# A change to a kernel

A Trainium2 kernel in Tile. Each change is traced through the code before it is run; then its result is given, and at the end why.

## The inputs

From the reference program:

~~~python
D_MODEL = 1024
BATCH = 1
SEQ = 512
DEPTH = 2
HG_HEADS = 4
HG_DK = 128
HG_DV = 128
HG_CHUNK = 64
HG_QK = HG_HEADS * HG_DK
HG_W = HG_HEADS * HG_DV
SG_GROUPS = 4
SG_CHUNK = 128
SG_W = 512
SG_GW = SG_W // SG_GROUPS
AT_QHEADS = 8
AT_KVHEADS = 2
AT_HD = 64
AT_WINDOW = 128
AT_BLOCK = 128
AT_W = AT_QHEADS * AT_HD
AT_KVW = AT_KVHEADS * AT_HD
ROPE_THETA = 10000.0
N_BRANCH = 3
EPS = 1e-6
N_IN = 3 * HG_QK + 2 * HG_W + 3 * SG_W + 2 * AT_W + 2 * AT_KVW + N_BRANCH * D_MODEL
kernel_name = 'hybrid_hgrn2_gmlp_swa_gated_block'
_drawn_inputs = setup_inputs
def setup_inputs(seed: int = 0) -> dict:
    key = jax.random.key(seed)
    ks = jax.random.split(key, 16)
    f32 = jnp.float32
    nrm = lambda k, shape, scale: jax.random.normal(k, shape, f32) * scale
    return {
        'x': jax.random.normal(ks[0], (BATCH, SEQ, D_MODEL), f32),
        'w_in': nrm(ks[1], (DEPTH, D_MODEL, N_IN), D_MODEL ** -0.5),
        'norm_gain': 1.0 + nrm(ks[2], (DEPTH, D_MODEL), 0.02),
        'lb_logits': nrm(ks[3], (DEPTH, 2 * HG_QK), 1.0),
        'hg_norm_gain': 1.0 + nrm(ks[4], (DEPTH, HG_HEADS, HG_DV), 0.02),
        'sg_ln_gain': 1.0 + nrm(ks[5], (DEPTH, SG_W), 0.02),
        'sg_ln_bias': nrm(ks[6], (DEPTH, SG_W), 0.02),
        'w_spatial': nrm(ks[7], (DEPTH, SG_GROUPS, SG_CHUNK, SG_CHUNK), SG_CHUNK ** -0.5),
        'b_spatial': 1.0 + nrm(ks[8], (DEPTH, SG_GROUPS, SG_CHUNK), 0.02),
        'q_norm_gain': 1.0 + nrm(ks[9], (DEPTH, AT_HD), 0.02),
        'k_norm_gain': 1.0 + nrm(ks[10], (DEPTH, AT_HD), 0.02),
        'sink_logits': nrm(ks[11], (DEPTH, AT_QHEADS), 0.5),
        'w_branch_a': nrm(ks[12], (DEPTH, HG_W, D_MODEL), HG_W ** -0.5),
        'w_branch_b': nrm(ks[13], (DEPTH, SG_W, D_MODEL), SG_W ** -0.5),
        'w_branch_c': nrm(ks[14], (DEPTH, AT_W, D_MODEL), AT_W ** -0.5),
        'w_out': nrm(ks[15], (DEPTH, D_MODEL, D_MODEL), D_MODEL ** -0.5),
    }
def setup_inputs(seed=0):
    import zlib
    import numpy as np
    out = dict(_drawn_inputs(seed))
    spreads = {}
    factors = {'hg_norm_gain': 6.476,
     'sg_ln_gain': 8.0,
     'sg_ln_bias': 8.0,
     'b_spatial': 8.0,
     'q_norm_gain': 8.0,
     'k_norm_gain': 8.0,
     'sink_logits': 8.0}
    for name, (base, spread) in spreads.items():
        noise = np.random.default_rng([zlib.crc32(name.encode()), seed]).standard_normal(out[name].shape)
        drawn = base * np.exp(spread * noise) if base else spread * noise
        out[name] = __import__('jax').numpy.asarray(drawn.astype(out[name].dtype))
    for name, factor in factors.items():
        out[name] = (out[name] * factor).astype(out[name].dtype)
    return out
~~~

## The kernel

This version passes the check below.

~~~python
import numpy as np
import concourse.bass as bass
from concourse import mybir
from concourse.masks import make_identity
F32 = mybir.dt.float32
F32R = mybir.dt.float32r
I32 = mybir.dt.int32
AF = mybir.ActivationFunctionType
ALU = mybir.AluOpType
AX = mybir.AxisListType.X
PSUM = bass.MemoryType.PSUM
P = 128
D = 1024
T = 512
L = 2
NT = T // P
KT = D // P
H = 4
EPS = 1e-6
NEG = -3.0e38
GC1 = 0.044715
GC2 = 2.0 * 0.7978845608028654
C_QA, C_FF, C_FB, C_IA, C_ZA = 0, 512, 1024, 1536, 2048
C_UB, C_VB, C_ZB = 2560, 3072, 3584
C_QC, C_KV, C_ZC = 4096, 4608, 4864
C_GA, C_GB, C_GC = 5376, 6400, 7424
R_LNG, R_LNB, R_BS, R_GQ, R_GQS, R_GK, R_GKS, R_SINK, R_LEN = 0, 512, 1024, 1536, 1600, 1664, 1728, 1792, 1800
V_LB, V_HG, V_LEN = 0, 16, 24
def weight_plan():
    plan = []
    def nat(c):
        plan.append(("n", c, 0))
        plan.append(("n", c, 1))
    for c in (C_QC, C_QC + 256):
        nat(c)
    for g in range(2):
        plan.append(("z", g))
    nat(C_KV)
    for g in range(2, 4):
        plan.append(("z", g))
    for c in (C_IA, C_IA + 256):
        nat(c)
    for h in range(H):
        for c in (C_QA, C_FF, C_FB, C_ZA):
            plan.append(("t", c + P * h))
    for br, cg in ((2, C_GC), (0, C_GA), (1, C_GB)):
        if br == 0:
            nat(C_VB)
            nat(C_VB + 256)
            for g in range(4):
                plan.append(("t", C_UB + P * g))
                plan.append(("t", C_ZB + P * g))
        for j in range(KT):
            plan.append(("t", cg + P * j))
            if j % 2 == 0:
                plan.append(("b", br, j))
    for u in range(4):
        plan.append(("o", u, 0))
        plan.append(("o", u, 1))
    return plan
PLAN = weight_plan()
NW = len(PLAN)
def pack_weights(w_in, wa, wb, wc, wo):
    out = np.empty((L * NW, P, 1024), w_in.dtype)
    for l in range(L):
        wi = w_in[l].reshape(KT, P, -1)
        wcp = wc[l].reshape(2, 4, 64, D).transpose(1, 0, 2, 3)
        br = [w.reshape(4, P, D) for w in (wa[l], wb[l], wcp)]
        w2 = wo[l].reshape(KT, P, D)
        for i, it in enumerate(PLAN):
            if it[0] == "t":
                blk = wi[:, :, it[1] : it[1] + P]
            elif it[0] == "z":
                g = C_ZC + it[1] * 64
                blk = np.concatenate([wi[:, :, g : g + 64], wi[:, :, g + 256 : g + 320]], axis=2)
            elif it[0] == "n":
                blk = wi[4 * it[2] : 4 * it[2] + 4, :, it[1] : it[1] + 256]
            elif it[0] == "b":
                w = br[it[1]]
                j = it[2]
                blk = np.concatenate([w[:, :, j * P : (j + 1) * P], w[:, :, (j + 1) * P : (j + 2) * P]], axis=0)
            else:
                blk = w2[4 * it[2] : 4 * it[2] + 4, :, it[1] * 256 : it[1] * 256 + 256]
            out[l * NW + i] = blk.transpose(1, 0, 2).reshape(P, 1024)
    return out
def custom(tile, off, dims):
    a = tile[:]
    return bass.AP(a.tensor, a.offset + off, [list(a.ap[0])] + [list(d) for d in dims])
def hybrid_kernel(tc, x, wpk, brow, gainb, pvec, wsp, trig, amask, imask, out):
    nc = tc.nc
    from contextlib import ExitStack
    with ExitStack() as es:
        cp = es.enter_context(tc.tile_pool(name="const", bufs=1))
        wp = es.enter_context(tc.tile_pool(name="wts", bufs=4))
        sb = es.enter_context(tc.tile_pool(name="work", bufs=2))
        pp = es.enter_context(tc.tile_pool(name="psum", bufs=3, space=PSUM))
        dp = es.enter_context(tc.tile_pool(name="spill", bufs=1, space=bass.MemoryType.DRAM))
        build(nc, tc, cp, wp, sb, pp, dp, x, wpk, brow, gainb, pvec, wsp, trig, amask, imask, out)
N_RAW, N_HI, N_LO = 4, 4, 4
N_M4, N_T2, N_PM, N_PS = 19, 8, 3, 5
def build(nc, tc, cp, wp, sb, pp, dp, x, wpk, brow, gainb, pvec, wsp, trig, amask, imask, out):
    V, S, G, E = nc.vector, nc.scalar, nc.gpsimd, nc.tensor
    cnt = [0]
    def nm(s):
        cnt[0] += 1
        return f"{s}_{cnt[0]}"
    def m4(shape=(P, 1024), dt=F32):
        return sb.tile(list(shape), dt, name=nm("m4"), tag="m4", bufs=N_M4)
    def t2(shape=(P, 512), dt=F32):
        return sb.tile(list(shape), dt, name=nm("t2"), tag="t2", bufs=N_T2)
    def small(n):
        return sb.tile([P, n], F32, name=nm("sm"), tag="small", bufs=24)
    def ps_main(shape=(P, 512)):
        return pp.tile(list(shape), F32, name=nm("pm"), tag="pm", bufs=N_PM)
    def ps_side(shape=(P, 512), dt=F32):
        return pp.tile(list(shape), dt, name=nm("ps"), tag="ps", bufs=N_PS)
    wstate = {"loaded": 0, "conv": 0}
    raws, his, los = {}, {}, {}
    def w_load_to(i):
        while wstate["loaded"] < min(i, L * NW):
            k = wstate["loaded"]
            t = wp.tile([P, 1024], F32, name=nm("wr"), tag="wr", bufs=N_RAW)
            pin(nc.sync.dma_start(t, wpk[k]))
            raws[k] = t
            wstate["loaded"] += 1
    def w_conv_to(i, order=None):
        while wstate["conv"] < min(i, L * NW):
            k = wstate["conv"]
            w_load_to(k + 1)
            r = raws.pop(k)
            hi = wp.tile([P, 1024], F32R, name=nm("wh"), tag="wh", bufs=N_HI)
            lo = wp.tile([P, 1024], F32R, name=nm("wl"), tag="wl", bufs=N_LO)
            split(r, hi, lo, order)
            his[k], los[k] = hi, lo
            wstate["conv"] += 1
    def split(src, hi_dst, lo_dst, order=None):
        a = S.copy(hi_dst, src)
        b = V.tensor_tensor(lo_dst, src, hi_dst.bitcast(F32), ALU.subtract)
        if order is not None:
            order(a)
            order(b)
    pin = tc.keep_in_program_order
    wi = [0]
    def w_next():
        i = wi[0]
        wi[0] += 1
        w_conv_to(i + 1)
        return his[i], los[i]
    def w_ahead(n):
        w_conv_to(wi[0] + n)
        w_load_to(wi[0] + n + N_RAW)
    def x_tile(src, tb):
        t = m4()
        pin(nc.sync.dma_start(t, src[tb * P : (tb + 1) * P, :]))
        return t
    def load_gain(l):
        t = m4()
        pin(nc.sync.dma_start(t, gainb[l].partition_broadcast(P)))
        return t
    xt = [x_tile(x, 0)]
    w_load_to(1)
    gain = load_gain(0)
    w_load_to(2)
    xt += [x_tile(x, tb) for tb in range(1, NT)]
    x1 = dp.tile([T, D], F32, name="x1")
    touch = small(1)
    V.memset(touch, 0.0)
    S.activation(touch, touch, AF.Sigmoid)
    ident = cp.tile([P, P], F32, name="ident")
    make_identity(nc, ident)
    identr = cp.tile([P, P], F32R, name="identr")
    V.tensor_copy(identr, ident)
    warm = ps_side()
    for _ in range(32):
        E.matmul(warm[:, :P], ident, ident, start=True, stop=True)
    def rstd(ss, n, scale, eng):
        v, y, a = small(n), small(n), small(n)
        eng.tensor_scalar(v, ss, scale, EPS, ALU.mult, ALU.add)
        eng.tensor_scalar(y.bitcast(I32), v.bitcast(I32), -0.5, float(0x5F3759DF), ALU.mult, ALU.add)
        eng.tensor_scalar_mul(v, v, -0.5)
        for _ in range(3):
            eng.tensor_tensor(a, y, y, ALU.mult)
            eng.tensor_tensor(a, a, v, ALU.mult)
            eng.scalar_tensor_tensor(y, a, 1.5, y, ALU.add, ALU.mult)
        return y
    def rope_row(l):
        rr = cp.tile([P, R_LEN - R_GQ], F32, name=nm("rr"), tag="rr", bufs=1)
        pin(nc.sync.dma_start(rr, brow[l, R_GQ:].partition_broadcast(P)))
        return rr
    def rope_tables(rr):
        tabs = cp.tile([P, 4, NT, 64], F32, name=nm("tabs"), tag="tabs", bufs=1)
        for i, sc in enumerate((0.125, 0.125, 1.0, 1.0)):
            gb = rr[:, 64 * i : 64 * i + 64].unsqueeze(1).broadcast_to((P, NT, 64))
            pin(V.scalar_tensor_tensor(tabs[:, i], trg[:, i % 2], sc, gb, ALU.mult, ALU.mult))
        return tabs
    def gate_consts(l, eng):
        br = cp.tile([P, R_GQ], F32, name=nm("br"), tag="br", bufs=1)
        eng.dma_start(br, brow[l, :R_GQ].partition_broadcast(P))
        ws = cp.tile([P, 4, P], F32, name=nm("ws"), tag="ws", bufs=1)
        eng.dma_start(ws, wsp[l])
        return br, ws
    class Prelude:
        def __init__(self, gain):
            self.gain = gain
            self.xs = {}
            self.r = {}
            self.hth = sb.tile([P, KT, T], F32R, name=nm("hth"), tag="hth", bufs=1)
            self.htl = sb.tile([P, KT, T], F32R, name=nm("htl"), tag="htl", bufs=1)
        def stats(self, tbs, eng, order=None):
            n = len(tbs)
            ss = small(n)
            for i, tb in enumerate(tbs):
                self.xs[tb] = m4()
                a = S.activation(self.xs[tb], xt[tb], AF.Square, accum_out=ss[:, i : i + 1])
                if order is not None:
                    order(a)
            r = rstd(ss, n, 1.0 / D, eng)
            for i, tb in enumerate(tbs):
                self.r[tb] = r[:, i : i + 1]
        def scale(self, tbs):
            for tb in tbs:
                V.scalar_tensor_tensor(self.xs[tb], xt[tb], self.r[tb], self.gain, ALU.mult, ALU.mult)
        def turn(self, tb, order=None):
            for half in range(2):
                pt = ps_side((P, 4, P))
                for k in range(4):
                    kk = half * 4 + k
                    E.transpose(pt[:, k, :], self.xs[tb][:, kk * P : (kk + 1) * P], ident)
                ks, ts = slice(4 * half, 4 * half + 4), slice(tb * P, (tb + 1) * P)
                split(pt, self.hth[:, ks, ts], self.htl[:, ks, ts], order)
    pre = Prelude(gain)
    pre.stats([0], V, pin)
    w_conv_to(1, pin)
    pre.scale([0])
    w_conv_to(2, pin)
    pre.stats([1], V, pin)
    pre.turn(0, pin)
    pre.scale([1])
    w_conv_to(3, pin)
    pre.turn(1, pin)
    w_conv_to(4, pin)
    pre.stats([2, 3], V, pin)
    trg = cp.tile([P, 2, NT, 64], F32, name="trg")
    pin(nc.sync.dma_start(trg, trig))
    rr = rope_row(0)
    w_load_to(N_RAW)
    am = cp.tile([P, 3 * P], F32, name="am")
    nc.sync.dma_start(am, amask)
    im = cp.tile([P, 5, 32], I32, name="im")
    nc.sync.dma_start(im, imask)
    pvc = cp.tile([P, V_LEN], F32, name="pvc")
    nc.sync.dma_start(pvc, pvec)
    lb = cp.tile([P, L, 8], F32, name="lb")
    oml = cp.tile([P, L, 8], F32, name="oml")
    def lower_bounds():
        lg = pvc[:, V_LB : V_LB + 16].rearrange("p (l c) -> p l c", l=L)
        mx = small(8)
        V.tensor_tensor(mx, lg[:, 0, :], lg[:, 1, :], ALU.max)
        ex = cp.tile([P, L, 8], F32, name="ex")
        for l in range(L):
            V.tensor_tensor(ex[:, l, :], lg[:, l, :], mx, ALU.subtract)
        S.activation(ex, ex, AF.Exp)
        den = small(8)
        V.tensor_tensor(den, ex[:, 0, :], ex[:, 1, :], ALU.add)
        rden = small(8)
        V.reciprocal(rden, den)
        for l in range(L):
            V.tensor_tensor(ex[:, l, :], ex[:, l, :], rden, ALU.mult)
        V.tensor_tensor(lb[:, 0, :], ex[:, 0, :], ex[:, 0, :], ALU.subtract)
        cs = small(8)
        V.tensor_tensor(cs, ex[:, 0, :], ex[:, 1, :], ALU.add)
        V.tensor_tensor(lb[:, 1, :], cs, ex[:, 0, :], ALU.subtract)
        V.tensor_scalar_max(lb, lb, 0.0)
        V.tensor_scalar(oml, lb, -1.0, 1.0, ALU.mult, ALU.add)
    def nat_pair(units, hth, htl, pair, mid=None):
        po = ps_main((P, 2, 256))
        for k in range(2):
            if k == 1 and mid is not None:
                mid()
            tb = 2 * pair + k
            n = 0
            for kt in range(8):
                wh, wl = units[kt // 4]
                o = (kt % 4) * 256
                lh = hth(kt, tb)
                ll = htl(kt, tb)
                for a, b in ((lh, wh), (ll, wh), (lh, wl)):
                    E.matmul(po[:, k, :], a, b[:, o : o + 256], start=n == 0, stop=n == 23)
                    n += 1
        return po
    def t_block(wh, wl, o, mvh, mvl, nk, mid=None):
        po = ps_main()
        n = 0
        for kt in range(nk):
            if kt == nk // 2 and mid is not None:
                mid()
            a = wh[:, o + kt * P : o + (kt + 1) * P]
            b = wl[:, o + kt * P : o + (kt + 1) * P]
            for s, m in ((a, mvh(kt)), (a, mvl(kt)), (b, mvh(kt))):
                E.matmul(po, s, m, start=n == 0, stop=n == 3 * nk - 1)
                n += 1
        return po
    sides = []
    credit = [0.0]
    turn = [0]
    WIDTH = 2
    def step(waiting):
        act = [g for g in sides[:WIDTH] if g not in waiting]
        if not act:
            return None
        turn[0] += 1
        g = act[turn[0] % len(act)]
        try:
            c = next(g)
        except StopIteration:
            sides.remove(g)
            return 0.0
        if c is None:
            waiting.append(g)
            return 0.0
        return c
    def advance(us):
        credit[0] += us
        waiting = []
        while sides and credit[0] > 0:
            c = step(waiting)
            if c is None:
                break
            credit[0] -= c
        credit[0] = min(credit[0], 2.0 * us if sides else 0.0)
    def flush(upto=()):
        while sides and (not upto or any(u in sides for u in upto)):
            step([])
        credit[0] = min(credit[0], 0.0)
    for l in range(L):
        hth, htl = pre.hth, pre.htl
        hg = pvc[:, V_HG + 4 * l : V_HG + 4 * l + 4]
        def hnat(t):
            return lambda kt, tb: t[:, kt, tb * P : (tb + 1) * P]
        def htok(t):
            return lambda kt: t[:, kt, :]
        hN = (hnat(hth), hnat(htl))
        hT = (htok(hth), htok(htl))
        def yget(ts):
            return lambda kt: ts[kt // 2][:, kt % 2, :]
        def ytiles():
            return [m4((P, 2, T), F32R) for _ in range(2)], [m4((P, 2, T), F32R) for _ in range(2)]
        def between(us, extra):
            if extra is not None:
                extra()
            advance(us)
        def nat_units(handlers, us, mids=()):
            n = len(handlers)
            u = []
            for pair in range(2):
                for i in range(n):
                    if pair == 0:
                        u.append((w_next(), w_next()))
                    extra = mids[i] if pair == 0 and i < len(mids) else None
                    po = nat_pair(u[i], *hN, pair, lambda: between(us, extra))
                    if pair == 1:
                        w_ahead(i + 1)
                    handlers[i](pair, po)
                    advance(us)
        def main_t():
            po = t_block(*w_next(), 0, *hT, KT, lambda: advance(2.6))
            w_ahead(1)
            return po
        qt = [None] * NT
        ktt = []
        vC = t2((P, NT, P))
        def norm_rope(src, nh, it, pair):
            w = 2 * nh * 64
            s4 = src.rearrange("p b (h d) -> p b h d", d=64)
            sq, a, b = t2(), t2(), t2()
            S.activation(sq[:, :w].rearrange("p (b n) -> p b n", b=2), src, AF.Square)
            a4 = a[:, :w].rearrange("p (b h d) -> p b h d", b=2, d=64)
            b4 = b[:, :w].rearrange("p (b h d) -> p b h d", b=2, d=64)
            tC = tabs[0][:, it, 2 * pair : 2 * pair + 2, :].unsqueeze(2).broadcast_to((P, 2, nh, 64))
            tS = tabs[0][:, it + 1, 2 * pair : 2 * pair + 2, :].unsqueeze(2).broadcast_to((P, 2, nh, 64))
            V.tensor_tensor(a4, s4, tC, ALU.mult)
            V.tensor_tensor(b4[:, :, :, 0:32], s4[:, :, :, 32:64], tS[:, :, :, 0:32], ALU.mult)
            V.tensor_tensor(b4[:, :, :, 32:64], s4[:, :, :, 0:32], tS[:, :, :, 32:64], ALU.mult)
            ss = small(2 * nh)
            V.tensor_reduce(ss, sq[:, :w].rearrange("p (h d) -> p h d", d=64), AX, ALU.add)
            V.tensor_tensor(a[:, :w], a[:, :w], b[:, :w], ALU.add)
            r = rstd(ss, 2 * nh, 1.0 / 64, V)
            return a[:, :w].rearrange("p (h d) -> p h d", d=64), r.unsqueeze(2).broadcast_to((P, 2 * nh, 64))
        def rope_q(u, pair, po):
            q8, r = norm_rope(po, 4, 0, pair)
            yield 3.0
            yield None
            V.tensor_tensor(q8, q8, r, ALU.mult)
            qn = m4((P, 8, P), F32R)
            split(q8, qn[:, :, 0:64], qn[:, :, 64:128])
            yield None
            yield None
            yield None
            yield None
            yield None
            yield None
            for k in range(2):
                tb = 2 * pair + k
                if qt[tb] is None:
                    qt[tb] = m4((P, 8, P), F32R)
                pt = ps_side((P, 4, P), F32R)
                for i in range(4):
                    E.transpose(pt[:, i, :], qn[:, 4 * k + i, :], identr)
                S.copy(qt[tb][:, 4 * u : 4 * u + 4, :], pt.bitcast(F32))
            yield 0.5
        def rope_k(pair, po):
            S.copy(vC[:, 2 * pair : 2 * pair + 2, :], po[:, :, 128:256])
            k4, r = norm_rope(po[:, :, 0:128], 2, 2, pair)
            yield 1.5
            yield None
            V.tensor_tensor(k4, k4, r, ALU.mult)
            k8 = k4.unsqueeze(2).broadcast_to((P, 4, 2, 64))
            kn = m4((P, 2, 4, 2, 64), F32R)
            split(k8, kn[:, 0], kn[:, 1])
            yield None
            yield None
            if not ktt:
                ktt.extend((m4((P, 2, T), F32R), m4((P, 2, T), F32R)))
            for hl in range(2):
                pt = ps_side((P, 4, P), F32R)
                for i in range(4):
                    E.transpose(pt[:, i, :], kn[:, hl, i].rearrange("p a d -> p (a d)"), identr)
                dst = ktt[hl][:, :, 2 * pair * P : 2 * (pair + 1) * P].rearrange("p h (b t) -> p b h t", b=2)
                S.copy(dst, pt.bitcast(F32).rearrange("p (b h) t -> p b h t", b=2))
            yield 0.5
        def begin(g):
            next(g)
            sides.append(g)
        def do_q(u):
            return lambda pair, po: begin(rope_q(u, pair, po))
        def do_kv(pair, po):
            begin(rope_k(pair, po))
        def attention(qb):
            k0, k1 = max(qb - 1, 0), min(qb + 2, NT)
            nkb = k1 - k0
            nk = nkb * P
            off = (k0 - qb + 1) * P
            rc, dn, mxs, m, esk = small(8), small(8), small(8), small(8), small(8)
            sms = []
            for h in range(8):
                g = h // 4
                if h % 2 == 0:
                    sm2 = m4((P, 2, nk))
                sms.append(sm2[:, h % 2, :])
                sp = ps_side()
                E.matmul(sp[:, :nk], qt[qb][:, h, :], ktt[0][:, g, k0 * P : k1 * P], start=True, stop=False)
                E.matmul(sp[:, :nk], qt[qb][:, h, :], ktt[1][:, g, k0 * P : k1 * P], start=False, stop=True)
                V.tensor_tensor_reduce(
                    sms[h], sp[:, :nk], am[:, off : off + nk], 1.0, NEG, ALU.add, ALU.max, mxs[:, h : h + 1]
                )
                yield 0.5
                if h == 3:
                    yield None
            V.tensor_tensor(m, mxs, sink, ALU.max)
            V.tensor_tensor(esk, sink, m, ALU.subtract)
            V.tensor_scalar_mul(m, m, -1.0)
            for h in range(8):
                S.activation(sms[h], sms[h], AF.Exp, bias=m[:, h : h + 1], accum_out=dn[:, h : h + 1])
            S.activation(esk, esk, AF.Exp)
            V.tensor_tensor(dn, dn, esk, ALU.add)
            V.reciprocal(rc, dn)
            yield 0.5
            yield None
            for h in range(8):
                V.tensor_scalar_mul(sms[h], sms[h], rc[:, h : h + 1])
            yield 2.0
            yield None
            po = ps_side((P, 4, P))
            pes = {}
            for kb in range(nkb + 1):
                if kb < nkb:
                    for g in range(2):
                        pt = ps_side((P, 4, P))
                        for i in range(4):
                            E.transpose(pt[:, i, :], sms[4 * g + i][:, kb * P : (kb + 1) * P], ident)
                        pes[kb, g] = t2((P, 4, P))
                        S.copy(pes[kb, g], pt)
                if kb > 0:
                    for g in range(2):
                        E.matmul(
                            po[64 * g : 64 * g + 64],
                            vC[:, k0 + kb - 1, 64 * g : 64 * g + 64],
                            pes[kb - 1, g],
                            start=kb == 1,
                            stop=kb == nkb,
                            tile_position=(0, 64 * g),
                        )
                yield 0.0
                yield None
            o = t2((P, 4, P))
            qs = slice(qb * P, (qb + 1) * P)
            for i in range(2):
                V.tensor_tensor(o[:, 2 * i : 2 * i + 2], po[:, 2 * i : 2 * i + 2], szc[i][:, :, qs], ALU.mult)
                split(o[:, 2 * i : 2 * i + 2], yCh[i][:, :, qs], yCl[i][:, :, qs])
            yield 1.5
        def rest_of_prelude():
            for tb in (2, 3):
                pre.turn(tb)
        def second_half():
            pre.scale([2, 3])
            tabs.append(rope_tables(rr))
        tabs = []
        sink = rr[:, R_SINK - R_GQ : R_SINK - R_GQ + 8]
        nat_units([do_q(0), do_q(1)], 2.6, (second_half, rest_of_prelude))
        szc = [m4((P, 2, T)) for _ in range(2)]
        for g in range(4):
            if g == 2:
                nat_units([do_kv], 2.6)
                if l == 0:
                    lower_bounds()
            po = main_t()
            sg = t2()
            S.activation(sg, po, AF.Sigmoid)
            V.tensor_tensor(szc[g // 2][:, g % 2, :], po, sg, ALU.mult)
            advance(2.6)
        flush()
        yCh, yCl = ytiles()
        att = [attention(qb) for qb in range(NT)]
        sides.extend(att)
        vA = [m4((P, 2, 512)) for _ in range(2)]
        def do_ia(u):
            def f(pair, po):
                S.copy(vA[pair][:, :, u * 256 : (u + 1) * 256], po)
            return f
        nat_units([do_ia(0), do_ia(1)], 2.6)
        yAh, yAl = ytiles()
        br, ws = gate_consts(l, nc.sync)
        def gates(po, d, h, ff, kd):
            sf, sk = t2(), t2()
            S.activation(sf, po, AF.Sigmoid)
            S.activation(sk, po, AF.Sigmoid, scale=-1.0)
            c = 4 * d + h
            o, b = oml[:, l, c : c + 1], lb[:, l, c : c + 1]
            V.tensor_scalar(ff[:, 1 - d, :], sf, o, b, ALU.mult, ALU.add)
            V.tensor_scalar_mul(kd[:, d, :], sk, o)
        def gla(h, q, ff, kd, sz):
            ksum = t2()
            V.tensor_tensor(ksum, kd[:, 0, :], kd[:, 1, :], ALU.add)
            qd = m4((P, 2, T))
            V.tensor_tensor(qd, ff, q.unsqueeze(1).broadcast_to((P, 2, T)), ALU.mult)
            cb = ps_side((P, 4, 4, 32))
            pc = sb.tile([P, 4, 32], F32, name=nm("pc"), tag="pc", bufs=2)
            pm = m4((P, 4, 256))
            def q_op(t0, m):
                if m < 32:
                    return custom(qd, t0, ([2 * m, 16 // m], [T + m, 2], [1, m]))
                return qd[:, (t0 // m) & 1, t0 : t0 + min(m, P)]
            def k_mix(m):
                kx = t2()
                S.copy(
                    kx.rearrange("p (g b m) -> p g b m", b=2, m=m), custom(kd, 0, ([2 * m, nb // 2], [T + m, 2], [1, m]))
                )
                return kx
            def k_op(t0, m):
                return kd[:, (t0 // m) & 1, t0 : t0 + min(m, P)]
            def compact(slot, kk, qq):
                for j in range(16):
                    p0 = 32 * (j % 4)
                    E.matmul(
                        cb[p0 : p0 + 32, slot, j // 4, :], kk(32 * j), qq(32 * j),
                        start=True, stop=True, tile_position=(0, p0),
                    )
            def diag_dst(off, n):
                return custom(pm, off, ([512, 2], [384, 2], [1, n]))
            m, lvl, nb = 1, 0, T
            kx = k_mix(m)
            yield 1.5
            yield None
            compact(0, lambda t: ksum[:, t : t + 32], lambda t: q[:, t : t + 32])
            V.tensor_copy(pc, cb[:, 0])
            while m < 256:
                if m <= 8:
                    slot = (lvl + 1) % 4
                    compact(slot, lambda t: kx[:, t : t + 32], lambda t: q_op(t, m))
                    V.copy_predicated(pc, im[:, lvl, :].unsqueeze(1).broadcast_to((P, 4, 32)), cb[:, slot])
                elif m <= 32:
                    if m == 16:
                        dg = ps_side((P, 4, P))
                    for j in range(16):
                        jq = j if m == 16 else j ^ 1
                        p0, f0 = 32 * (j % 4), 32 * (jq % 4)
                        E.matmul(
                            dg[p0 : p0 + 32, j // 4, f0 : f0 + 32],
                            kx[:, 32 * j : 32 * j + 32] if m == 16 else k_op(32 * j, m),
                            q_op(32 * jq, m),
                            start=True, stop=True, tile_position=(0, p0),
                        )
                elif m == 64:
                    for j in range(8):
                        p0, f0 = 64 * (j % 2), 64 * ((j ^ 1) % 2)
                        E.matmul(
                            dg[p0 : p0 + 64, j // 2, f0 : f0 + 64], k_op(64 * j, m), q_op(64 * (j ^ 1), m),
                            start=True, stop=True, tile_position=(0, p0),
                        )
                    S.copy(diag_dst(0, P), dg.rearrange("p (a b) t -> p a b t", a=2))
                    for qu in range(4):
                        pr = slice(32 * qu, 32 * qu + 32)
                        V.copy_predicated(
                            diag_dst(32 * qu, 32)[pr],
                            im[pr, 4, :].unsqueeze(1).unsqueeze(1).broadcast_to((32, 2, 2, 32)),
                            pc[pr].rearrange("p (a b) t -> p a b t", a=2),
                        )
                else:
                    l128 = ps_side((P, 4, P))
                    for c in range(4):
                        E.matmul(l128[:, c, :], k_op(P * c, m), q_op(P * (c ^ 1), m), start=True, stop=True)
                    S.copy(
                        custom(pm, 128, ([512, 2], [128, 2], [1, P])), l128.rearrange("p (a b) t -> p a b t", a=2)
                    )
                ng = nb // 2
                fv = ff.rearrange("p s (g b) -> p s g b", b=2)
                for side in range(2):
                    for t, d in ((qd, side), (kd, 1 - side)):
                        v = t[:, side, :].rearrange("p (g b m) -> p g b m", b=2, m=m)[:, :, side, :]
                        f = fv[:, d, :, 1 - side]
                        V.tensor_tensor(v, v, f.unsqueeze(2).broadcast_to((P, ng, m)), ALU.mult)
                if m < 128:
                    ffn = sb.tile([P, 2, ng], F32, name=nm("f2"), tag="f2", bufs=2)
                    V.tensor_tensor(ffn, fv[:, :, :, 0], fv[:, :, :, 1], ALU.mult)
                    ff = ffn
                m *= 2
                nb //= 2
                lvl += 1
                if m <= 16:
                    kx = k_mix(m)
                yield 1.8
                yield None
            kt = ps_side((P, 4, P))
            for c in range(4):
                E.transpose(kt[:, c, :], k_op(P * c, m), ident)
            kts = t2((P, 4, P))
            S.copy(kts, kt)
            yield None
            st = ps_side((P, 2, P))
            for hf in range(2):
                for c in range(2):
                    E.matmul(
                        st[:, hf, :], kts[:, 2 * hf + c, :], vA[hf][:, c, h * P : (h + 1) * P], start=c == 0, stop=c == 1
                    )
            sts = t2((P, 2, P))
            S.copy(sts, st)
            yield None
            po = ps_side((P, 4, P))
            for t in range(4):
                hf = t // 2
                for c in range(2):
                    E.matmul(
                        po[:, t, :],
                        pm[:, 2 * hf + c, (t % 2) * P : (t % 2 + 1) * P],
                        vA[hf][:, c, h * P : (h + 1) * P],
                        start=c == 0,
                        stop=False,
                    )
                E.matmul(po[:, t, :], q_op(P * t, m), sts[:, 1 - hf, :], start=False, stop=True)
            y = t2((P, 4, P))
            S.activation(y, po, AF.Square)
            ss = small(4)
            V.tensor_reduce(ss, y, AX, ALU.add)
            r = rstd(ss, 4, 1.0 / P, V)
            yield 0.7
            yield None
            yield None
            V.tensor_tensor(y, po, r.unsqueeze(2).broadcast_to((P, 4, P)), ALU.mult)
            yield 0.7
            yield None
            pt = ps_side()
            for t in range(4):
                E.transpose(pt[:, t * P : (t + 1) * P], y[:, t, :], ident)
            yf = t2()
            V.tensor_tensor(yf, pt, sz, ALU.mult)
            split(yf, yAh[h // 2][:, h % 2, :], yAl[h // 2][:, h % 2, :])
            yield 1.5
        glas = []
        for h in range(H):
            po = main_t()
            q = sb.tile([P, T], F32, name=nm("q"), tag="q", bufs=2)
            S.copy(q, po)
            advance(2.6)
            ff, kd = m4((P, 2, T)), m4((P, 2, T))
            for d in range(2):
                po = main_t()
                gates(po, d, h, ff, kd)
                advance(2.6)
            po = main_t()
            sz = sb.tile([P, T], F32, name=nm("sz"), tag="sz", bufs=2)
            S.activation(sz, po, AF.Sigmoid)
            V.scalar_tensor_tensor(sz, po, hg[:, h : h + 1], sz, ALU.mult, ALU.mult)
            g = gla(h, q, ff, kd, sz)
            glas.append(g)
            sides.append(g)
            advance(2.6)
        acc = []
        def merge(yh, yl, fn):
            pend = None
            for j in range(KT):
                po = main_t()
                sg = t2()
                S.activation(sg, po, AF.Sigmoid)
                if j % 2 == 0:
                    pend = w_next()
                advance(2.6)
                po = t_block(*pend, (j % 2) * 512, yget(yh), yget(yl), 4)
                w_ahead(1)
                fn(j, po, sg)
                advance(2.6)
        def acc_c(j, po, sg):
            if j % 2 == 0:
                acc.append(m4((P, 2, T)))
            V.tensor_tensor(acc[j // 2][:, j % 2, :], po, sg, ALU.mult)
        def acc_a(j, po, sg):
            V.tensor_tensor(sg, po, sg, ALU.mult)
            a = acc[j // 2][:, j % 2, :]
            V.tensor_tensor(a, a, sg, ALU.add)
        flush(att)
        merge(yCh, yCl, acc_c)
        vg = [m4((P, 2, 512)) for _ in range(2)]
        uz = []
        yBh, yBl = ytiles()
        def gelu(po, dst, tmp):
            S.activation(tmp, po, AF.Square)
            V.tensor_scalar(tmp, tmp, GC1, 1.0, ALU.mult, ALU.add)
            V.tensor_tensor(tmp, po, tmp, ALU.mult)
            S.activation(tmp, tmp, AF.Sigmoid, scale=GC2)
            V.tensor_tensor(dst, po, tmp, ALU.mult)
        def do_vb(u):
            def f(pair, po):
                tmp = t2((P, 2, 256))
                gelu(po, vg[pair][:, :, u * 256 : (u + 1) * 256], tmp)
            return f
        nat_units([do_vb(0), do_vb(1)], 2.6)
        def ln_v():
            mv = small(8)
            mv2 = mv.rearrange("p (n c) -> p n c", c=2)
            for n in range(NT):
                st = small(6)
                V.bn_stats(st, vg[n // 2][:, n % 2, :])
                V.bn_aggr(mv2[:, n, :], st)
            r = rstd(mv2[:, :, 1], NT, 1.0, V)
            yield 2.5
            yield None
            for n in range(NT):
                v = vg[n // 2][:, n % 2, :]
                V.tensor_scalar(v, v, mv2[:, n, 0:1], r[:, n : n + 1], ALU.subtract, ALU.mult)
                V.tensor_tensor(v, v, br[:, R_LNG : R_LNG + 512], ALU.mult)
                V.tensor_tensor(v, v, br[:, R_LNB : R_LNB + 512], ALU.add)
                yield 1.5
        def spatial(g):
            po = ps_side((P, 4, P))
            for n in range(NT):
                E.matmul(po[:, n, :], vg[n // 2][:, n % 2, g * P : (g + 1) * P], ws[:, g, :], start=True, stop=True)
            y = t2((P, 4, P))
            bs = br[:, R_BS + g * P : R_BS + (g + 1) * P].unsqueeze(1).broadcast_to((P, 4, P))
            V.tensor_tensor(y, po, bs, ALU.add)
            yf = y.rearrange("p n t -> p (n t)")
            u = uz[g // 2][:, g % 2, :]
            V.tensor_tensor(yf, yf, u, ALU.mult)
            split(yf, yBh[g // 2][:, g % 2, :], yBl[g // 2][:, g % 2, :])
            yield 2.0
        lnv = ln_v()
        sides.append(lnv)
        spat = []
        for g in range(4):
            if g % 2 == 0:
                uz.append(m4((P, 2, T)))
            po = main_t()
            u = uz[g // 2][:, g % 2, :]
            tmp = t2()
            gelu(po, u, tmp)
            advance(2.6)
            po = main_t()
            tmp = t2()
            S.activation(tmp, po, AF.Sigmoid)
            V.tensor_tensor(tmp, po, tmp, ALU.mult)
            V.tensor_tensor(u, u, tmp, ALU.mult)
            advance(2.6)
        flush([lnv] + glas)
        for g in range(4):
            sides.append(spatial(g))
        merge(yAh, yAl, acc_a)
        flush()
        mgh, mgl = [], []
        def acc_b(j, po, sg):
            if j % 2 == 0:
                mgh.append(m4((P, 2, T), F32R))
                mgl.append(m4((P, 2, T), F32R))
            V.tensor_tensor(sg, po, sg, ALU.mult)
            a = acc[j // 2][:, j % 2, :]
            V.tensor_tensor(a, a, sg, ALU.add)
            split(a, mgh[j // 2][:, j % 2, :], mgl[j // 2][:, j % 2, :])
        merge(yBh, yBl, acc_b)
        def mnat(ts):
            return lambda kt, tb: ts[kt // 2][:, kt % 2, tb * P : (tb + 1) * P]
        xt = [x_tile(x if l == 0 else x1, tb) for tb in range(NT)]
        more = l + 1 < L
        if more:
            rr = rope_row(l + 1)
            pre = Prelude(load_gain(l + 1))
        mN = (mnat(mgh), mnat(mgl))
        def out_pair(un, u, pair, mid=None):
            po = nat_pair(un, *mN, pair, mid)
            for k in range(2):
                tb = 2 * pair + k
                xv = xt[tb][:, u * 256 : (u + 1) * 256]
                V.tensor_tensor(xv, xv, po[:, k, :], ALU.add)
                if not more:
                    S.dma_start(out[tb * P : (tb + 1) * P, u * 256 : (u + 1) * 256], xv)
                elif u == 3:
                    S.dma_start(x1[tb * P : (tb + 1) * P, :], xt[tb])
            if more and u == 3:
                pre.stats([2 * pair, 2 * pair + 1], V)
        for u in range(2):
            un = (w_next(), w_next())
            out_pair(un, u, 0)
            out_pair(un, u, 1)
            w_ahead(2)
        un = [(w_next(), w_next()) for _ in range(2)]
        out_pair(un[0], 2, 0)
        out_pair(un[1], 3, 0)
        out_pair(un[0], 2, 1, (lambda: pre.scale([0, 1])) if more else None)
        w_ahead(1)
        def first_turns():
            pre.turn(0)
            pre.turn(1)
        out_pair(un[1], 3, 1, first_turns if more else None)
        w_ahead(2)
def host_arrays(inputs):
    a = {k: np.asarray(v) for k, v in inputs.items()}
    ct = np.ascontiguousarray
    f = a["x"].dtype
    arrays = {}
    arrays["x"] = ct(a["x"].reshape(T, D))
    arrays["wpk"] = pack_weights(a["w_in"], a["w_branch_a"], a["w_branch_b"], a["w_branch_c"], a["w_out"])
    def swap(g):
        return np.concatenate([g[:, 32:], g[:, :32]], axis=1)
    qg, kg = a["q_norm_gain"], a["k_norm_gain"]
    arrays["brow"] = ct(
        np.concatenate(
            [
                a["sg_ln_gain"],
                a["sg_ln_bias"],
                a["b_spatial"].reshape(L, 512),
                qg,
                swap(qg),
                kg,
                swap(kg),
                a["sink_logits"],
            ],
            axis=1,
        )
    )
    arrays["gainb"] = ct(a["norm_gain"])
    lbl = a["lb_logits"].reshape(L, 8, P).transpose(2, 0, 1).reshape(P, 16)
    hgt = a["hg_norm_gain"].transpose(2, 0, 1).reshape(P, 8)
    arrays["pvec"] = ct(np.concatenate([lbl, hgt], axis=1))
    arrays["wsp"] = ct(a["w_spatial"].transpose(0, 3, 1, 2))
    half = 32
    inv = (10000.0 ** (-np.arange(half, dtype=np.float64) / half)).astype(np.float32)
    ang = np.arange(T, dtype=np.float32)[:, None] * inv[None, :]
    c = np.cos(ang.astype(np.float64)).astype(np.float32)
    s = np.sin(ang.astype(np.float64)).astype(np.float32)
    cc = np.concatenate([c, c], axis=1).reshape(NT, P, 64).transpose(1, 0, 2)
    sn = np.concatenate([-s, s], axis=1).reshape(NT, P, 64).transpose(1, 0, 2)
    arrays["trig"] = ct(np.stack([cc, sn], axis=1))
    qi, ki = np.arange(P)[:, None], np.arange(P)[None, :]
    arrays["amask"] = ct(
        np.concatenate(
            [np.where(ki >= qi, 0.0, NEG), np.zeros((P, P)), np.where(ki <= qi, 0.0, NEG)], axis=1
        ).astype(np.float32)
    )
    si, ti = (np.arange(P) % 32)[:, None], np.arange(32)[None, :]
    xr = si ^ ti
    masks = [(xr >= m) & (xr < 2 * m) for m in (1, 2, 4, 8)] + [xr < 16]
    arrays["imask"] = ct(np.stack(masks, axis=1).astype(np.int32))
    assert arrays["x"].dtype == f
    return arrays
NAMES = ["x", "wpk", "brow", "gainb", "pvec", "wsp", "trig", "amask", "imask"]
def kernel(**inputs):
    import concourse.bacc as bacc
    import concourse.tile as tile
    from concourse.bass_utils import run_bass_kernel_spmd
    arrays = host_arrays(inputs)
    nc = bacc.Bacc("TRN2", target_bir_lowering=False, num_devices=1)
    args = [
        nc.dram_tensor(f"in_{n}", arrays[n].shape, mybir.dt.from_np(arrays[n].dtype), kind="ExternalInput").ap()
        for n in NAMES
    ]
    out = nc.dram_tensor("out_0_dram", (T, D), F32, kind="ExternalOutput").ap()
    with tile.TileContext(nc) as tc:
        hybrid_kernel(tc, *args, out)
    r = run_bass_kernel_spmd(nc, [{f"in_{n}": arrays[n] for n in NAMES}], core_ids=[0])
    return r.results[0]["out_0_dram"].reshape(1, T, D)
~~~

## The check

Each version is built for the chip and then run in the instruction-level simulator with its race detector on. The run must end, and the outputs must be finite and agree with the reference within bounds. A version can fail by a data race, a semaphore race, a deadlock, NaN or inf, wrong values, a read of memory that it has not written, or a refusal by the build. The simulator fills memory that was never written with NaN and refuses most reads of bytes that still belong to an earlier tile. Tile gives a tile its slot at its first write; tiles of one tag take their slots in the order in which the code first writes them, while other ready work may be reordered; a deadlock over slots is found when the kernel is built.

## Change 1, to the kernel above

~~~diff
--- before.py
+++ after.py
@@ -173,25 +173,25 @@
     warm = ps_side()
     for _ in range(32):
         E.matmul(warm[:, :P], ident, ident, start=True, stop=True)
-    def rstd(ss, n, scale, eng):
+    def rstd(ss, n, scale, eng, order=lambda ins: None):
         v, y, a = small(n), small(n), small(n)
-        eng.tensor_scalar(v, ss, scale, EPS, ALU.mult, ALU.add)
-        eng.tensor_scalar(y.bitcast(I32), v.bitcast(I32), -0.5, float(0x5F3759DF), ALU.mult, ALU.add)
-        eng.tensor_scalar_mul(v, v, -0.5)
+        order(eng.tensor_scalar(v, ss, scale, EPS, ALU.mult, ALU.add))
+        order(eng.tensor_scalar(y.bitcast(I32), v.bitcast(I32), -0.5, float(0x5F3759DF), ALU.mult, ALU.add))
+        order(eng.tensor_scalar_mul(v, v, -0.5))
         for _ in range(3):
-            eng.tensor_tensor(a, y, y, ALU.mult)
-            eng.tensor_tensor(a, a, v, ALU.mult)
-            eng.scalar_tensor_tensor(y, a, 1.5, y, ALU.add, ALU.mult)
+            order(eng.tensor_tensor(a, y, y, ALU.mult))
+            order(eng.tensor_tensor(a, a, v, ALU.mult))
+            order(eng.scalar_tensor_tensor(y, a, 1.5, y, ALU.add, ALU.mult))
         return y
     def rope_row(l):
         rr = cp.tile([P, R_LEN - R_GQ], F32, name=nm("rr"), tag="rr", bufs=1)
         pin(nc.sync.dma_start(rr, brow[l, R_GQ:].partition_broadcast(P)))
         return rr
-    def rope_tables(rr):
+    def rope_tables(rr, order=lambda ins: None):
         tabs = cp.tile([P, 4, NT, 64], F32, name=nm("tabs"), tag="tabs", bufs=1)
         for i, sc in enumerate((0.125, 0.125, 1.0, 1.0)):
             gb = rr[:, 64 * i : 64 * i + 64].unsqueeze(1).broadcast_to((P, NT, 64))
-            pin(V.scalar_tensor_tensor(tabs[:, i], trg[:, i % 2], sc, gb, ALU.mult, ALU.mult))
+            order(V.scalar_tensor_tensor(tabs[:, i], trg[:, i % 2], sc, gb, ALU.mult, ALU.mult))
         return tabs
     def gate_consts(l, eng):
         br = cp.tile([P, R_GQ], F32, name=nm("br"), tag="br", bufs=1)
@@ -206,7 +206,7 @@
             self.r = {}
             self.hth = sb.tile([P, KT, T], F32R, name=nm("hth"), tag="hth", bufs=1)
             self.htl = sb.tile([P, KT, T], F32R, name=nm("htl"), tag="htl", bufs=1)
-        def stats(self, tbs, eng, order=None):
+        def stats(self, tbs, eng, order=None, order2=lambda ins: None):
             n = len(tbs)
             ss = small(n)
             for i, tb in enumerate(tbs):
@@ -214,12 +214,12 @@
                 a = S.activation(self.xs[tb], xt[tb], AF.Square, accum_out=ss[:, i : i + 1])
                 if order is not None:
                     order(a)
-            r = rstd(ss, n, 1.0 / D, eng)
+            r = rstd(ss, n, 1.0 / D, eng, order2)
             for i, tb in enumerate(tbs):
                 self.r[tb] = r[:, i : i + 1]
-        def scale(self, tbs):
+        def scale(self, tbs, order=lambda ins: None):
             for tb in tbs:
-                V.scalar_tensor_tensor(self.xs[tb], xt[tb], self.r[tb], self.gain, ALU.mult, ALU.mult)
+                order(V.scalar_tensor_tensor(self.xs[tb], xt[tb], self.r[tb], self.gain, ALU.mult, ALU.mult))
         def turn(self, tb, order=None):
             for half in range(2):
                 pt = ps_side((P, 4, P))
@@ -332,7 +332,9 @@
         while sides and (not upto or any(u in sides for u in upto)):
             step([])
         credit[0] = min(credit[0], 0.0)
+    tabs = []
     for l in range(L):
+        more = l + 1 < L
         hth, htl = pre.hth, pre.htl
         hg = pvc[:, V_HG + 4 * l : V_HG + 4 * l + 4]
         def hnat(t):
@@ -470,6 +472,7 @@
                 V.tensor_scalar_mul(sms[h], sms[h], rc[:, h : h + 1])
             yield 2.0
             yield None
+            yield None
             po = ps_side((P, 4, P))
             pes = {}
             for kb in range(nkb + 1):
@@ -502,9 +505,9 @@
             for tb in (2, 3):
                 pre.turn(tb)
         def second_half():
-            pre.scale([2, 3])
-            tabs.append(rope_tables(rr))
-        tabs = []
+            pre.scale([2, 3], pin)
+            if not tabs:
+                tabs.append(rope_tables(rr, pin))
         sink = rr[:, R_SINK - R_GQ : R_SINK - R_GQ + 8]
         nat_units([do_q(0), do_q(1)], 2.6, (second_half, rest_of_prelude))
         szc = [m4((P, 2, T)) for _ in range(2)]
@@ -620,7 +623,7 @@
                         f = fv[:, d, :, 1 - side]
                         V.tensor_tensor(v, v, f.unsqueeze(2).broadcast_to((P, ng, m)), ALU.mult)
                 if m < 128:
-                    ffn = sb.tile([P, 2, ng], F32, name=nm("f2"), tag="f2", bufs=2)
+                    ffn = sb.tile([P, 2, ng], F32, name=nm("f2"), tag=f"f2_{h % 2}_{lvl % 2}", bufs=1)
                     V.tensor_tensor(ffn, fv[:, :, :, 0], fv[:, :, :, 1], ALU.mult)
                     ff = ffn
                 m *= 2
@@ -763,6 +766,9 @@
             yield 2.0
         lnv = ln_v()
         sides.append(lnv)
+        if more:
+            rr = rope_row(l + 1)
+            tabs[0] = rope_tables(rr)
         spat = []
         for g in range(4):
             if g % 2 == 0:
@@ -796,9 +802,7 @@
         def mnat(ts):
             return lambda kt, tb: ts[kt // 2][:, kt % 2, tb * P : (tb + 1) * P]
         xt = [x_tile(x if l == 0 else x1, tb) for tb in range(NT)]
-        more = l + 1 < L
         if more:
-            rr = rope_row(l + 1)
             pre = Prelude(load_gain(l + 1))
         mN = (mnat(mgh), mnat(mgl))
         def out_pair(un, u, pair, mid=None):
@@ -806,13 +810,13 @@
             for k in range(2):
                 tb = 2 * pair + k
                 xv = xt[tb][:, u * 256 : (u + 1) * 256]
-                V.tensor_tensor(xv, xv, po[:, k, :], ALU.add)
+                pin(V.tensor_tensor(xv, xv, po[:, k, :], ALU.add))
                 if not more:
                     S.dma_start(out[tb * P : (tb + 1) * P, u * 256 : (u + 1) * 256], xv)
                 elif u == 3:
                     S.dma_start(x1[tb * P : (tb + 1) * P, :], xt[tb])
             if more and u == 3:
-                pre.stats([2 * pair, 2 * pair + 1], V)
+                pre.stats([2 * pair, 2 * pair + 1], V, None, pin)
         for u in range(2):
             un = (w_next(), w_next())
             out_pair(un, u, 0)
@@ -821,7 +825,7 @@
         un = [(w_next(), w_next()) for _ in range(2)]
         out_pair(un[0], 2, 0)
         out_pair(un[1], 3, 0)
-        out_pair(un[0], 2, 1, (lambda: pre.scale([0, 1])) if more else None)
+        out_pair(un[0], 2, 1, (lambda: pre.scale([0, 1], pin)) if more else None)
         w_ahead(1)
         def first_turns():
             pre.turn(0)
~~~

### Trace

1. Hunks in order.
- `rstd` takes an `order` hook. The arithmetic and the three `small` tiles are the same.
- `rope_tables` swaps the fixed `pin` for the hook. Tag `tabs`, bufs=1.
- `stats` gains `order2`; `scale` gains `order`.
- `tabs = []` moves before the layer loop; `more` moves to the top of the loop.
- `attention` gains one `yield None` before `po = ps_side((P, 4, P))`. This shifts the interleave on tags `ps` (5), `t2` (8) and `m4` (19).
- `second_half` pins `scale([2, 3])` and builds tables only `if not tabs`.
- `ffn` moves from tag `f2`, bufs=2, to tags `f2_{h%2}_{lvl%2}`, bufs=1.
- `rope_row(l+1)` and `tabs[0] = rope_tables(rr)` move up to just after `sides.append(lnv)`.
- The residual add, the next layer's `rstd` and `scale([0, 1])` are pinned.

2. Names. `more` is set before its first use, with True for l=0 and False for l=1. At l=0 `tabs` is empty, so `second_half` appends. It runs as `mids[0]` at k=1 of the first `nat_pair`, before `handlers[0]` calls `norm_rope`, which reads `tabs[0]`. At l=1 the list holds the tile set in layer 0 from `brow[1]`, written in all four slices `tabs[:, i]`, i=0..3. Layer 1 therefore reads its own gains.

3. Does the early `rr` take the single slot while layer 0 still reads it? Readers of the layer-0 `rr` are `rope_tables` and `sink`. `sink = rr[:, 256:264]` is bound at the top of the layer to the old tile and is read only in `attention`. `flush(att)` stands before `merge(yCh, yCl, acc_c)`, which stands before the new lines. Layer-0 `tabs` is read only in `norm_rope`, all traced before the `flush()` ahead of `ytiles()`. Both old tiles have their last reader earlier in the code than the new first write. The pinned `rr` load on the sync queue can wait for attention's `V.tensor_tensor(esk, sink, m, ...)`, which needs nothing later on that queue. At l=1 `sink` is sliced from the new `rr`, holding `brow[1]`'s sink logits.

4. `ffn` within one head. Levels m=1..64 are lvl=0..6, with ng=256, 128, 64, 32, 16, 8, 4. Level 0 reads the `m4` tile `ff` and writes tag `_0`. Level 1 reads `_0` and writes `_1`. Level 2 reads `_1` and writes a new `_0` tile; the old `_0` was last read at level 1. Level 6 writes `_0`, and level 7 (m=128) reads it and writes no `ffn`. No instruction writes the tag it reads, since `lvl += 1` follows the write.

5. `ffn` across heads: can heads h and h+2 be live together on one tag? `act` is taken from `sides[:WIDTH]` with WIDTH=2. Head 2 runs beside head 0 only if head 1 has left the list first. Heads are appended in order and have the same yields. Within one `advance`, each active generator runs until its `yield None`. The credit can run out first, but costs are at most 1.8 and `turn` alternates. Head 1 is appended eight `advance` calls after head 0 and would have to overtake it by a whole run. Even at equal pace, head 0's last `ffn` read at level 7 lies six or more `None` yields before its end, so it is traced long before head 1 can finish. Head 2's first `_0` write follows head 0's last read.

Space: tags `_0` take 2×256×4 = 2048 bytes and tags `_1` take 1024 bytes, for two parities, 6144 bytes against 4096 before. SBUF per partition in KiB: m4 76, t2 16, hth and htl 32, wr/wh/wl 48, q and sz 8, pc 1, br 6, ws 2, tabs 4, trg 2, am 1.5, rr about 1, ident pair 1, im 0.6, f2 6, small about 0.75. The total is about 206.5, close to the limit, so in bytes: 77824+16384+32768+49152+8192+1024+6144+2048+4096+2048+1536+1056+1024+640+6144+768 = 210848, plus pvc 96, lb 64, oml 64, ex 64 = 211136. The Trainium skill (SBUF — State Buffer) gives about 208 KiB usable. That leaves about 1,700 bytes, so it fits.

6. The extra `yield None` in `attention`. Each attention now needs one more `advance` round. In this phase `nat_units([do_ia...])` gives 8 calls and the head loop 32. One attention passes about 3+1+nkb+1 `None` yields: 7 to 8 rounds, plus credit limits. With two running at a time, four attentions need roughly 16 to 20 calls, so head 0 starts about one to two calls later than before.

Does the lag overrun `q` and `sz`, bufs=2? Head 2's `S.copy(q, po)` needs head 0's `q` released. Its readers are `qd` and `compact(0, ...)`, in gla's first two rounds. That copy is traced at call 8+17=25, and gla 0 starts near call 17 to 20. Head 2's `sz` is written at call 8+24=32, and head 0's `sz` is read in gla's last segment. gla needs about 15 rounds: 1, 8 levels, 2, 2, 1, and the last. If it starts at call 17 (its append is after call 15, then `advance`), it ends near 31 to 33. The margin is thin. If the read is traced after head 2's `S.activation(sz, ...)`, that write waits on a later Vector read, and `V.scalar_tensor_tensor(sz, ...)` follows it. Neither is pinned, and Tile may reorder other ready work. gla 0's tail needs `ps` and `t2` tiles. The `t2` tiles written later in the code include gla 0's `y` and `yf`; `gates` of head 3 likely comes after them. The `po` of `sz` holds one of 3 `pm` slots only. gla 0's tail uses no `pm` slot, so it can finish and free `sz`. No cycle is traced here.

7. `ps` during attention. `po` is held over nkb+1 rounds, with `pt` tiles consumed at once by `S.copy`. Two attentions hold 2 slots. One attention and one gla hold `po`, `cb` and `dg`, 3 of 5. Two glas hold `cb`, `dg` twice, 4 of 5, and `l128` is taken only after that head's `dg` was copied at m=64. The yield delays `po`, which shortens no supply.

8. New pins on Vector. The pinned order is adds of (2,0), adds of (3,0), rstd[0,1], `scale([0,1])`, adds of (2,1), adds of (3,1), rstd[2,3], then `scale([2,3])` in layer 1. Each reads only results traced earlier: rstd reads `ss` from the Square after the adds, and `scale` reads `self.r`. Pins follow code order, so they add edges only forward. `self.xs` and `small` slots come from tiles whose readers are earlier. In layer 0, `scale([2,3])` is pinned ahead of the tables and needs only the unpinned `rstd`. All operands and engines are unchanged.

9. Weighing. Values are unchanged and space fits by under 2 KiB. The residual risk is a slot cycle from the shifted interleave or the pins, none traced. The riskiest new access is the early overwrite of `rr` and `tabs`, closed by `flush(att)` standing before it. The forecast is a pass.

Verdict before the run: it passes the check (chance of passing: 71 in 100).

### Result

The version passed the check.

## Why change 1 passed

A near version deadlocked:

~~~text
DeadlockException: Deadlock detected!
Tile br_1047_6853 (needed by I-6854, InstDMACopy from kernel.py::198) is waiting for a slot of tag 'br' of pool 'const' (bufs=1); all of that tag's slots are held by br_233_1409.
Tile ws_1048_6855 (needed by I-6856, InstDMACopy from kernel.py::200) is waiting for a slot of tag 'ws' of pool 'const' (bufs=1); all of that tag's slots are held by ws_234_1411.
Tile f2_377_2214 (needed by I-2215, InstTensorTensor from kernel.py::627) is waiting for a slot of tag 'f2' of pool 'work' (bufs=2); all of that tag's slots are held by f2_373_2137, f2_375_2190.
[cut]
~~~

From that version to this one:

~~~diff
--- before.py
+++ after.py
@@ -188,9 +188,9 @@
         pin(nc.sync.dma_start(rr, brow[l, R_GQ:].partition_broadcast(P)))
         return rr
-    def rope_tables(rr):
+    def rope_tables(rr, order=lambda ins: None):
         tabs = cp.tile([P, 4, NT, 64], F32, name=nm("tabs"), tag="tabs", bufs=1)
         for i, sc in enumerate((0.125, 0.125, 1.0, 1.0)):
             gb = rr[:, 64 * i : 64 * i + 64].unsqueeze(1).broadcast_to((P, NT, 64))
-            pin(V.scalar_tensor_tensor(tabs[:, i], trg[:, i % 2], sc, gb, ALU.mult, ALU.mult))
+            order(V.scalar_tensor_tensor(tabs[:, i], trg[:, i % 2], sc, gb, ALU.mult, ALU.mult))
         return tabs
     def gate_consts(l, eng):
@@ -508,5 +508,5 @@
             pre.scale([2, 3], pin)
             if not tabs:
-                tabs.append(rope_tables(rr))
+                tabs.append(rope_tables(rr, pin))
         sink = rr[:, R_SINK - R_GQ : R_SINK - R_GQ + 8]
         nat_units([do_q(0), do_q(1)], 2.6, (second_half, rest_of_prelude))
@@ -624,5 +624,5 @@
                         V.tensor_tensor(v, v, f.unsqueeze(2).broadcast_to((P, ng, m)), ALU.mult)
                 if m < 128:
-                    ffn = sb.tile([P, 2, ng], F32, name=nm("f2"), tag="f2", bufs=2)
+                    ffn = sb.tile([P, 2, ng], F32, name=nm("f2"), tag=f"f2_{h % 2}_{lvl % 2}", bufs=1)
                     V.tensor_tensor(ffn, fv[:, :, :, 0], fv[:, :, :, 1], ALU.mult)
                     ff = ffn
~~~

The weak point was `ffn` in `gla`. `V.tensor_tensor(ffn, fv[:, :, :, 0], fv[:, :, :, 1], ALU.mult)` reads the previous `ffn` while writing the next, so one head needs two slots at each write after its first, which reads the `m4` tile `ff`. `WIDTH = 2` lets two heads run together.

With `tag="f2", bufs=2`, each head can hold one slot that only its own next write frees. The near version's message shows that state: f2_377_2214 waits while f2_373_2137 and f2_375_2190 hold both slots, one per head by the numbers: after f2_375_2190 and its write come a `kx` tile and its copy, and then the 16 matmuls and 4 multiplies of m=32 end at 2213. The same head's next level would have one more instruction, the `copy_predicated`. The `br` and `ws` waits are likely downstream: layer-1 loads waiting on `ln_v` and `spatial` of layer 0. The diff also takes `pin` off the layer-1 tables; the printed lines name no wait on `tabs` or `rr`, and that line was not run apart.

The rule is Tile's slot rule as the check states it, confirmed by the message.

`tag=f"f2_{h % 2}_{lvl % 2}", bufs=1` gives neighbouring heads separate tags and alternates levels, so each write waits on readers traced earlier. Heads h and h+2 share tags, but `sides[:WIDTH]` admits h+2 only once one of the two earlier heads has ended. The cost is 6144 bytes against 4096.

The starting kernel also has `tag="f2", bufs=2`. It was likely protected by timing alone, with heads not overlapping in their levels, and the added `yield None` in `attention` likely removed that gap (not run in isolation).

On a chip. No chip run of this version is shown, and a pass in the simulator leaves that open.

The trace in hindsight. Steps 4 and 5 decided it, clearing the new `f2` tags; step 9 ranked `rr`/`tabs` riskiest instead.

- Step 5: "about 206.5"; the listed terms give 205.9 KiB. The byte sum holds.
- Step 6: `sz` "at call 8+24=32"; it follows call 8+23=31. Its "7 to 8 rounds" counts only an attention's `None` yields; with the last segment an attention takes 8 to 9.
- Step 7: "4 of 5"; `cb` is last read at m=8, before `dg` is first written at m=16, so those tiles hold 2. For the same reason "3 of 5" for one attention and one gla is 2.
- Step 8: "needs only the unpinned `rstd`"; `scale` also reads `xt` and `gain`. Its pinned order leaves out the adds of u=0 and u=1, which are pinned before those of (2,0).

Step 6's start calls were estimates, and step 8 guessed at the unprinted `keep_in_program_order`. The run settles the thin `sz` margin, the pins and space for this build.

To carry over. When a change shifts the interleave of generators that share a pool tag, count the slots for each tile written from its predecessor of that tag: one held per live generator, plus one for the write in hand. Separate tags by generator and by step parity remove the dependence on timing.
